# A change to a kernel

A Trainium2 kernel in raw Bass. Each change is traced through the code before it is run; then its result is given, and at the end why.

## The inputs

From the reference program:

~~~python
D_MODEL = 2048
BATCH = 1
SEQ = 256
DEPTH = 1
CHUNK = 64
Q_BLOCK = 128
SB_HEADS = 8
SB_HEAD_DIM = 128
D_SB = SB_HEADS * SB_HEAD_DIM
D_CONV = D_MODEL // 2
CONV_WIDTH = 31
D_FF = 4 * D_MODEL
EPS = 1e-6
IN_SPLITS = (D_SB, D_SB, D_SB, D_CONV, D_CONV, D_MODEL, D_MODEL)
D_IN = sum(IN_SPLITS)
MEM_LEN = 256
RMS_EPS = 1e-6
DN_HEAD_DIM = 128
DN_WIDTH = D_MODEL // 2
DN_HEADS = DN_WIDTH // DN_HEAD_DIM
DN_CONV = 4
DN_CHUNK = 64
RW_HEAD_DIM = 64
RW_WIDTH = D_MODEL - DN_WIDTH
RW_HEADS = RW_WIDTH // RW_HEAD_DIM
RW_DECAY_LORA = 64
RW_AAA_LORA = 64
RW_GATE_LORA = 128
RW_GN_EPS = 64e-5
DN_COLS = 4 * DN_WIDTH + 2 * DN_HEADS
RW_COLS = 3 * RW_WIDTH + RW_DECAY_LORA + RW_AAA_LORA + RW_GATE_LORA
IN_COLS = DN_COLS + RW_COLS
XA_HEADS = 4
XA_HEAD_DIM = 128
XA_WIDTH = XA_HEADS * XA_HEAD_DIM
FFN_HIDDEN = 4 * D_MODEL
_drawn_inputs = setup_inputs
def setup_inputs(seed=0):
    out = dict(first_inputs(seed))
    for name, value in second_inputs(seed + 1).items():
        if name != "x":
            out[name + "_2"] = value
    return out
def setup_inputs(seed=0):
    import zlib
    import numpy as np
    out = dict(_drawn_inputs(seed))
    spreads = {}
    factors = {'g_conv_ln': 3.865,
     'b_conv_ln': 4.654,
     'g_post_mix': 3.362,
     'g_pre_mlp': 3.772,
     'g_post_mlp': 4.06,
     'mix_norm_w_2': 4.854,
     'dn_norm_w_2': 64.0,
     'rw_w2_2': 64.0,
     'rw_a0_2': 5.393,
     'rw_a2_2': 5.964,
     'rw_k_k_2': 64.0,
     'rw_k_a_2': 8.0,
     'rw_ln_w_2': 175.908,
     'rw_ln_b_2': 200.0,
     'xa_norm_w_2': 42.911,
     'mem_norm_w_2': 43.053,
     'ffn_norm_w_2': 35.328,
     'final_norm_w_2': 21.082}
    for name, (base, spread) in spreads.items():
        noise = np.random.default_rng([zlib.crc32(name.encode()), seed]).standard_normal(out[name].shape)
        drawn = base * np.exp(spread * noise) if base else spread * noise
        out[name] = jnp.asarray(drawn.astype(out[name].dtype))
    for name, factor in factors.items():
        out[name] = (out[name] * factor).astype(out[name].dtype)
    return out
~~~

## The kernel

This version passes the check below. Parts that the changes do not touch are left out, as marked.

~~~python
from contextlib import ExitStack
import numpy as np
import concourse.bass as bass
from concourse import mybir
F32 = mybir.dt.float32
F32R = mybir.dt.float32r
ALU = mybir.AluOpType
ACT = mybir.ActivationFunctionType
AX = mybir.AxisListType
P = 128
T = 256
D = 2048
DT = D // P
EPS = 1e-6
PAD = 4
COLS = T + PAD
BW = 256
KG = 4
RING = 4
# ... lines 20 to 39 left out
LEVELS = 7
HALF = P // 2
# ... lines 42 to 47 left out
    before = (i[:, None] < i[None, :]).astype(np.float32)
# ... lines 49 to 65 left out
        self.k0, self.x_from, self.bias, self.tiles, self.norm = k0, x_from, bias, tiles, norm
# ... lines 67 to 69 left out
        self.groups = k // (P * self.kg)
        self.blocks = n // self.bw
        self.b0, self.s0, self.sum0, self.sq0 = plan.blocks, plan.slabs, plan.sums, plan.squares
# ... lines 73 to 87 left out
        self.sem, self.names, self.n = sem, names, 0
    def at(self, name, r=0):
        return r * len(self.names) + self.names.index(name) + 1
    def done(self, ins, name, r=0):
        self.n += 1
        assert self.at(name, r) == self.n, (name, r, self.names[(self.n - 1) % len(self.names)])
        ins.then_inc(self.sem, 1)
    def wait(self, eng, name, r=0):
        eng.wait_ge(self.sem, self.at(name, r))
class Plan:
    def __init__(self):
        self.blocks = self.slabs = self.sums = self.squares = self.halves = 0
        self.stages = []
def build_program(nc, a, out):
    plan = Plan()
    ctx = ExitStack()
    with ctx:
# ... lines 105 to 112 left out
        def sem(name):
            return ctx.enter_context(nc.semaphore(name))
        raw = at("raw", [P, RING, KG, BW], F32)
        hi = at("hi", [P, RING, KG, BW], F32R)
        lo = at("lo", [P, RING, KG, BW], F32R)
# ... lines 118 to 125 left out
        xb = at("xb", [P, DT, 2 * T], F32R)
        work_at = top[0]
        work = at("work", [P, 64, COLS], F32)
# ... lines 129 to 136 left out
        def const(name):
            return cst[:, CONSTS.index(name), :]
        def v1(name, i=0):
            return vec[:, V1[name] + i:V1[name] + i + 1]
        pg = ctx.enter_context(nc.psum_tensor("pg", [P, 2, 2, 2 * T], F32))
        p4 = ctx.enter_context(nc.psum_tensor("p4", [P, 4, 512], F32))
        ps = [p4[:, n] for n in range(4)]
        w_in = a["w_in"]
        TA, TB, TQ, TK, TV, TGS, TGC, TY = 0, 8, 16, 24, 32, 0, 40, 56
# ... lines 146 to 162 left out
        raw_in = [sem(f"raw_in{n}") for n in range(RING)]
        hi_ready = sem("hi_ready")
        lo_ready = sem("lo_ready")
        slab_used = sem("slab_used")
        half_out = sem("half_out")
        evacuated = sem("evacuated")
# ... lines 169 to 177 left out
        glu_sig, glu_u = sem("glu_sig"), sem("glu_u")
        att_z, att_zs, att_ln, att_sp, att_s, att_t = [sem("att_" + n) for n in ("z", "zs", "ln", "sp", "s", "t")]
        att_a, att_vt, att_o, att_hi, att_lo, att_vp = [sem("att_" + n) for n in ("a", "vt", "o", "hi", "lo", "vp")]
# ... lines 181 to 187 stand in the diff
        acc_turned, acc_added, acc_tile, acc_first = [sem("acc_" + n) for n in ("turned", "added", "tile", "first")]
        mem_sq, mem_sum, mem_rs, mem_hi, kv_out, kv_in = [sem(n) for n in ("mem_sq", "mem_sum", "mem_rs", "mem_hi",
                                                                           "kv_out", "kv_in")]
        MEM, MEM_SQ, MEM_SUM, MEM_RS, ADD_TMP = 32, 48, 50, 51, 52
        seq = {"dve": 0, "act": 0}
        def dve_link(ins):
            seq["dve"] += 1
            ins.then_inc(dve_seq, 1)
            nc.vector.wait_ge(dve_seq, seq["dve"])
# ... lines 197 to 200 left out
        def run_blocks(eng, n, unroll, body, after=None, each=None):
# ... lines 202 to 217 left out
        def load_weights(sp, g, part=0):
            w = g.w.rearrange("(k p) n -> p k n", p=P)
            def one(v, j):
                slot, turn, s = g.slab(v // g.unroll, v % g.unroll, j)
                k = g.k0 // P + j * KG
                sp.wait_ge(lo_ready, s + 1)
                sp.dma_start(raw[:, slot], w[:, k:k + KG, g.n0 + v * BW:g.n0 + (v + 1) * BW]).then_inc(raw_in[slot], 16)
# ... lines 225 to 231 left out
            def block(i, v):
                first = sp.snap(g.n0 + (i * g.unroll + v) * g.bw) if not isinstance(i, int) else g.n0 + (i * g.unroll + v) * g.bw
                for j in range(g.groups):
                    slot, turn, s = g.slab(i, v, j)
                    k = g.k0 // P + j * g.kg
                    sp.wait_ge(lo_ready, s + 1)
                    sp.dma_start(wide(raw[:, slot]) if g.tokens else raw[:, slot],
                                 w[:, k:k + g.kg, bass.ds(first, g.bw)]).then_inc(raw_in[slot], 16)
            run_blocks(sp, g.blocks, g.unroll, block)
        def split_hi_one(act, g, j):
            slot, turn, s = g.slab(0, 0, j)
            act.wait_ge(raw_in[slot], turn * 16 + 16)
            act.wait_ge(slab_used, s + 1)
            nc.scalar.activation(hi[:, slot], raw[:, slot], ACT.Copy).then_inc(hi_ready, 1)
        def split_lo_one(dve, g, j):
            slot, turn, s = g.slab(0, 0, j)
            dve.wait_ge(hi_ready, s + 1)
            nc.vector.tensor_tensor(lo[:, slot], raw[:, slot], hi[:, slot].bitcast(F32), ALU.subtract).then_inc(lo_ready, 1)
        def split_hi(act, g, i, v, each=None, left=0):
            for j in range(g.groups - left):
                slot, turn, s = g.slab(i, v, j)
                act.wait_ge(raw_in[slot], turn * 16 + 16)
                act.wait_ge(slab_used, s + 1)
                nc.scalar.activation(hi[:, slot, :, 0:g.tiles * P], raw[:, slot, :, 0:g.tiles * P], ACT.Copy).then_inc(hi_ready, 1)
                if each:
                    each()
        def take_half(act, g, i, v):
# ... lines 259 to 261 left out
            par = (g.b0 + v) % 2
            act.wait_ge(slab_used, g.slab(i, v, g.groups - 1)[2] + 1 + RING)
# ... lines 264 to 272 left out
        def gemm_act(act, g, after=None, follows=None, each=None, left=0, after_first=False):
# ... lines 274 to 285 left out
        def split_lo(dve, g, i, v, each=None, left=0):
            for j in range(g.groups - left):
                slot, turn, s = g.slab(i, v, j)
                dve.wait_ge(hi_ready, s + 1)
                wide_ = slice(0, g.tiles * P)
                nc.vector.tensor_tensor(lo[:, slot, :, wide_], raw[:, slot, :, wide_], hi[:, slot, :, wide_].bitcast(F32),
                                        ALU.subtract).then_inc(lo_ready, 1)
                if each:
                    each()
        def evacuate(dve, g, i, v):
            t = i * g.unroll + v
            par = (g.b0 + v) % 2
            into, tile, off = g.dst
            if g.tokens:
                dve.wait_ge(slab_used, g.slab(i, v, g.groups - 1)[2] + 1 + RING)
# ... lines 301 to 342 left out
            nc.vector.scalar_tensor_tensor(out=sq[:, :, :], in0=sq[:, :, :], scalar=0.0,
                                           in1=rs[:, None, :].to_broadcast([P, 2, T]), op0=ALU.max,
                                           op1=ALU.mult).then_inc(scaled, 1)
            dve.wait_ge(scaled, own_sq)
            nc.vector.tensor_tensor(sq[:, :, :], sq[:, :, :], sq[:, :, :], ALU.mult).then_inc(squared, 1)
            dve.wait_ge(squared, own_sq)
            nc.vector.tensor_copy(place, sq[:, :, :]).then_inc(rounded, 1)
# ... lines 350 to 362 stand in the diff
                after(n)
        def tokens_slab(pe, g, par, j, slot, s):
            first, last = j == 0, j == g.groups - 1
# ... lines 366 to 371 left out
            pe.wait_ge(lo_ready, s + 1 + RING)
# ... lines 373 to 376 left out
            ins.then_inc(slab_used, 1)
        def gemm_pe(pe, g, after=None, x_tiles=None, of=None, each=None, begun=0):
            def block(i, v, waits=False):
                par = (g.b0 + v) % 2
                k0 = begun if begun and not i and not v else 0
                pe.wait_ge(evacuated, g.b0 + i * g.unroll + v + 1)
                for j in range(g.groups):
                    slot, turn, s = g.slab(i, v, j)
# ... lines 385 to 387 left out
                    elif waits:
                        pe.wait_ge(x_ready, x_tiles + KG * (j + 1))
                    if g.tokens:
                        tokens_slab(pe, g, par, j, slot, s)
# ... lines 392 to 400 stand in the diff
                    pe.wait_ge(lo_ready, s + 1 + RING)
                    for t in range(g.tiles):
                        c = t * P
                        for k in range(k0, KG):
                            kk = g.x_from + j * KG + k
                            ins = nc.tensor.matmul(pg[:, par, t, 0:T], lhsT=lo[:, slot, k, c:c + P],
                                                   rhs=g.x[:, kk, 0:T], start=False,
                                                   stop=(j == g.groups - 1 and k == KG - 1))
                    ins.then_inc(slab_used, 1)
# ... lines 410 to 421 left out
        def first_act(act, j):
            act.wait_ge(resid_in[j], 16)
            for k in range(4 * j, 4 * j + 4):
                nc.scalar.activation(xb[:, k, 0:T], resid[:, k], ACT.Copy, scale=v1("g_pre_mix", k)).then_inc(first_hi, 1)
# ... lines 426 to 428 left out
        def first_dve(dve, j):
            for k in range(4 * j, 4 * j + 4):
                dve.wait_ge(first_hi, k + 1)
                nc.vector.scalar_tensor_tensor(out=xb[:, k, T:2 * T], in0=resid[:, k], scalar=v1("g_pre_mix", k),
                                               in1=xb[:, k, 0:T].bitcast(F32), op0=ALU.mult,
                                               op1=ALU.subtract).then_inc(x_ready, 1)
# ... lines 435 to 439 left out
        def norm_act(act, n, src, off, tile0, ready, k0=0):
# ... lines 441 to 490 left out
        def norm_pool(pool, n, each=None):
# ... lines 492 to 507 left out
        xm = small[:, 120:136]
# ... lines 509 to 518 left out
        def token_beside_act(act, g):
            def after(m):
# ... lines 521 to 546 left out
                ins = nc.vector.tensor_scalar(token_diag[:, t], const("ident"), token_inv[:, t:t + 1], None, ALU.mult)
# ... lines 548 to 599 left out
        def gained_beside_act(act, g, n, m, gain):
            def after(b):
# ... lines 602 to 626 left out
        def gained_beside_dve(dve, m, gain):
            def after(b):
# ... lines 629 to 633 left out
        def norm_pe(pe, n, k0=0, k1=DT):
# ... lines 635 to 662 left out
        def y_beside_act(act, g, e, n, weight):
            def after(m):
# ... lines 665 to 749 left out
        both = lambda name: const(name)[:, None, :].to_broadcast([P, 2, P])
        def att_pe(pe, m):
# ... lines 752 to 762 left out
            if m % 2 == 0:
# ... lines 764 to 772 left out
                nc.tensor.transpose(ps[2][:, 0:P], v[:, 0:P], const("ident"))
                nc.tensor.transpose(ps[2][:, P:T], v[:, P:T], const("ident")).then_inc(att_vp, 1)
# ... lines 775 to 780 left out
        def att_act(act, m):
            h = m // 2
            if m % 2 == 0 and h > 0:
                act.wait_ge(att_o, h)
                nc.scalar.activation(xb[:, h - 1, 0:T], ps[3][:, 0:T], ACT.Copy).then_inc(att_hi, 1)
            if h >= SB_H:
                return
            if m % 2 == 0:
# ... lines 789 to 791 left out
                nc.scalar.activation(vt[:, :, :], ps[2][:, 0:T].rearrange("p (a b) -> p a b", a=2),
                                     ACT.Copy).then_inc(att_vt, 1)
# ... lines 794 to 800 left out
        def att_dve(dve, m):
            h = m // 2
            if m % 2 == 0 and h > 0:
                dve.wait_ge(att_hi, h)
                nc.vector.tensor_tensor(xb[:, h - 1, T:2 * T], ps[3][:, 0:T], xb[:, h - 1, 0:T].bitcast(F32),
                                        ALU.subtract).then_inc(att_lo, 1)
            if h >= SB_H:
                return
            if m % 2 == 0:
# ... lines 810 to 814 left out
                dve_link(nc.vector.scalar_tensor_tensor(out=la[:, :], in0=zs[:, :], scalar=0.0, in1=la[:, :],
                                                        op0=ALU.max, op1=ALU.add))
                nc.vector.tensor_tensor(diag(la), diag(la), both("before"), ALU.mult).then_inc(att_sp, 1)
            else:
                dve.wait_ge(att_s, h + 1)
                dve_link(nc.vector.tensor_tensor(zs[:, :], zs[:, :], ps[1][:, 0:3 * P], ALU.subtract))
# ... lines 821 to 827 stand in the diff
            for c in range(c0, c1):
                ins = nc.tensor.matmul(ps[0][:, 0:T], lhsT=const("ones"), rhs=work[:, TY + c, PAD:COLS],
                                       start=(c == 0), stop=(c == 7))
# ... lines 831 to 839 left out
        def ln_act(act, m):
            if m == 0:
                act.wait_ge(ln_mid, 1)
                nc.scalar.activation(ln_tmp, conv_y, ACT.Square).then_inc(ln_sq, 1)
            if m == 2:
# ... lines 845 to 853 stand in the diff
            if m == 5:
                act.wait_ge(ln_f, 1)
                nc.scalar.activation(xb[:, 8:16, 0:T], conv_y, ACT.Copy).then_inc(ln_hi, 1)
        def ln_mid_dve(dve):
            dve.wait_ge(ln_sum, 1)
            nc.vector.scalar_tensor_tensor(out=conv_y, in0=ps[0][:, None, 0:T].to_broadcast([P, 8, T]),
                                           scalar=-1.0 / CV, in1=conv_y, op0=ALU.mult, op1=ALU.add).then_inc(ln_mid, 1)
        def ln_dve(dve, m):
            if m == 2:
# ... lines 863 to 875 stand in the diff
                                        ALU.subtract).then_inc(x_ready, 16)
        gates = lambda t0: work[:, t0:t0 + DT, PAD:COLS]
        def pair(x, m, a0=0, a1=T):
            return x[:, 2 * m:2 * m + 2, a0:a1]
        def gate_act(act, t0, m, done):
            nc.scalar.activation(pair(gates(t0), m), pair(gates(t0), m), ACT.Sigmoid).then_inc(done, 1)
        def merge_act(act, m):
            if m >= 0:
                act.wait_ge(merged, m + 1)
                nc.scalar.activation(pair(xa, m), pair(gates(TGS), m), ACT.Copy).then_inc(merged_hi, 1)
        def merge_dve(dve, m):
            if m >= 1:
                dve.wait_ge(merged_hi, m)
                nc.vector.tensor_tensor(pair(xa, m - 1, T, 2 * T), pair(gates(TGS), m - 1),
                                        pair(xa, m - 1).bitcast(F32), ALU.subtract).then_inc(x_ready, 2)
            if m < 8:
# ... lines 892 to 897 stand in the diff
            c = NV1 + V2[name] + i
            return vec[:, c:c + 1]
        w2in = a["w_in_2"]
        DQ, DK, DV, DZ, RR, RK, RV, RL, RG, GA, GB = 0, 8, 16, 24, 32, 40, 48, 56, 57, 58, 59
        g_dn = Gemm(plan, "dn", w2in, D, 0, 1024, xa, "normed", (work, DQ, PAD), norm=4)
        g_gab = Gemm(plan, "gab", w2in, D, 4096, BW, xa, "normed", (work, GA, PAD), tiles=1, norm=4)
# ... lines 904 to 907 left out
        g_rv = Gemm(plan, "rw v", w2in, D, 4112 + 2048, 1024, xa, "normed", (work, RV, PAD), norm=4)
        g_oa = Gemm(plan, "w_out dn", a["w_out_2"], D // 2, 0, D, xb, "add", (resid, 0, 0))
        g_ob = Gemm(plan, "w_out rw", a["w_out_2"], D // 2, 0, D, xb, "add", (resid, 0, 0), x_from=8, k0=D // 2)
        g_xq = Gemm(plan, "xa_q", a["xa_wq_2"], D, 0, 512, xa, "normed", (work, 8, PAD), norm=5)
        g_xo = Gemm(plan, "xa_o", a["xa_wo_2"], 512, 0, D, xb, "add", (resid, 0, 0))
# ... lines 913 to 921 left out
        slot = lambda name, n: over(name, [P, 8, P], "xb", 4096 * n)
# ... lines 923 to 951 left out
        rw_nm = [over(f"rw_nm{c}", [P, 8, HALF], "xa", 2048 * c) for c in range(2)]
# ... lines 953 to 955 left out
        rw_xx = over("rw_xx", [P, 2, 2, 4, HALF], "xa", 8192)
        rw_xt = over("rw_xt", [P, 8, P], "xa", 12288)
        rw_mat = {n: over("rw_" + n, [P, 8, P], "xa", 16384 + 4096 * i) for i, n in enumerate(("ba", "ka", "br", "kr"))}
        rw_g2 = over("rw_g2", [P, 1024], "xa", 20480)
        xs = over("xs", [P, 8, T], "work", 16 * COLS * 4)
        xp = over("xp", [P, 8, T], "work", 16 * COLS * 4 + 8192)
        xv = over("xv", [P, 4, 2, P], "work", 16 * COLS * 4 + 16384)
# ... lines 963 to 967 left out
        FOUR = {"a": (0, slice(0, 4)), "b": (1, slice(4, 8))}
        LOW, HIGH = slice(0, HALF), slice(HALF, P)
        half4 = lambda n: ps[n][:, 0:T].rearrange("p (b c) -> p b c", b=4)
        pair4 = lambda n: p4[:, 2 * n:2 * n + 2, T:2 * T].rearrange("p x (b c) -> p x b c", b=4)
        swapped = ((LOW, HIGH), (HIGH, LOW))
        def inverse_pe(pe, S, r, upper, nm, xx, tt):
            last = LEVELS - 1
            for l in range(LEVELS):
                for s_, (n, four) in FOUR.items():
                    if l < last:
                        (S.first if not l else S.pool or S.dve).wait(pe, f"m{l}{s_}", r)
                    if l:
                        S.dve.wait(pe, f"u{l - 1}{s_}", r)
# ... lines 981 to 990 left out
                                ins = nc.tensor.matmul(half4(2 * n)[h, m], lhsT=nm[0][h, 4 * n + m], rhs=const("ident")[h, h],
                                                       start=True, stop=True)
# ... lines 993 to 996 left out
                for s_, (n, four) in FOUR.items():
                    S.act.wait(pe, f"t{l}{s_}", r)
# ... lines 999 to 1011 left out
        def inverse_act(act, S, r, xx, tt, xt):
            yield
            for l in range(1, LEVELS):
                h = slice(0, P) if l + 1 < LEVELS else LOW
                for s_, (n, four) in FOUR.items():
                    S.pe.wait(act, f"t{l}{s_}", r)
                    if l > 1:
                        S.pe.wait(act, f"u{l - 1}{s_}", r)
                    S.act.done(nc.scalar.activation(tt[h, four], half4(2 * n)[h], ACT.Copy), f"t{l}{s_}", r)
                if l + 1 == LEVELS:
                    S.dve.wait(act, f"u{l - 1}b", r)
# ... lines 1023 to 1028 left out
        eye = masks[:, LEVELS - 1, None, :].to_broadcast([P, 4, HALF])
        def inverse_m0_dve(S, r, n_, nm):
            for s_, (n, four) in FOUR.items():
                S.first.done(nc.vector.tensor_tensor(nm[0][:, four], n_[:, four, LOW], mask(0), ALU.mult), f"m0{s_}", r)
        def inverse_x0_dve(dve, S, r, nm, xx):
            S.first.wait(dve, "m0b", r)
            for h, o in swapped:
# ... lines 1036 to 1044 stand in the diff
                        S.dve.done(nc.vector.tensor_tensor(nm[0][:, four], n_[:, four, LOW], mask(l + 1), ALU.mult),
                                   f"m{l + 1}{s_}", r)
                    if not l:
                        S.dve.done(nc.vector.tensor_tensor(xx[:, n, 0], eye, half4(2 * n), ALU.subtract), f"u0{s_}", r)
                yield
                if not l:
                    continue
                for s_, (n, four) in FOUR.items():
                    S.dve.wait(dve, f"u{l - 1}{s_}", r)
                    S.pe.wait(dve, f"u{l}{s_}", r)
                    if l < last:
                        ins = nc.vector.tensor_tensor(xx[:, n], xx[:, n], pair4(n), ALU.subtract)
                    else:
                        ins = nc.vector.tensor_scalar(xt[LOW, four, HIGH], half4(2 * n + 1)[LOW], -1.0, None, ALU.mult)
                    S.dve.done(ins, f"u{l}{s_}", r)
                yield
        class Trio:
            def __init__(self, name, pe, dve, act, pool=None):
                self.pool = Steps(sem(f"{name}_pool"), pool) if pool else None
                self.pe, self.dve, self.act = (Steps(sem(f"{name}_{e}"), x) for e, x in
                                               (("pe", pe), ("dve", dve), ("act", act)))
                self.first = self.dve
        all4 = p4[:, :, :].rearrange("p a (b c) -> p (a b) c", b=2)
        dn_tap, dn_acc, dn_sig, dn_silu = [sem("dn_" + n) for n in ("tap", "acc", "sig", "silu")]
# ... lines 1069 to 1158 left out
            L2.dve.done(nc.vector.tensor_tensor(k, k, l2_rn[:, 1:8:2], ALU.mult), "done", b)
# ... lines 1160 to 1240 left out
                nc.tensor.transpose(q2(0, n), col.to_broadcast([P, P]), const("ident"))
            for n, (hh, c) in enumerate(units):
                col = gt[:, 16 + 8 * c + H + hh:16 + 8 * c + H + hh + 1]
                ins = nc.tensor.transpose(q2(2, n), col.to_broadcast([P, P]), const("ident"))
# ... lines 1245 to 1262 left out
                ins = nc.tensor.transpose(q2(2, n), chunk(DV + H + hh, c), const("ident"))
# ... lines 1264 to 1266 left out
                ins = nc.tensor.transpose(q2(0, hh), chunk(DK + H + hh, 0), const("ident"))
# ... lines 1268 to 1300 left out
        def dn_act(act, r):
# ... lines 1302 to 1325 left out
            four = lambda n: ps[n].rearrange("p (b c) -> p b c", b=4)
# ... lines 1327 to 1406 left out
            DF.dve.done(nc.vector.tensor_tensor(dn_o, dn_o, work[:, DZ:DZ + 8, PAD:COLS], ALU.mult), "o2")
# ... lines 1408 to 1413 left out
            DF.dve.done(nc.vector.tensor_tensor(xb[:, 0:8, T:2 * T], dn_o, xb[:, 0:8, 0:T].bitcast(F32), ALU.subtract), "lo")
# ... lines 1415 to 1420 left out
        def step_of(gen):
            return lambda: next(gen, None)
# ... lines 1423 to 1430 left out
        lora_in, zeroed = sem("lora_in"), sem("zeroed")
        l_shifted, k_shifted, r_shifted, v_shifted = [sem(n + "_shifted") for n in "lkrv"]
# ... lines 1433 to 1437 left out
        def shift_dve(dve, g, first, shifted, m):
            dve.wait_ge(evacuated, g.b0 + m + 3)
            t0 = first + 2 * m
            dve_link(nc.vector.tensor_tensor(shift_d[:, :, :], work[:, t0:t0 + 2, PAD - 1:COLS - 1],
                                             work[:, t0:t0 + 2, PAD:COLS], ALU.subtract))
            for j in range(2):
                x = work[:, t0 + j, PAD:COLS]
                ins = nc.vector.scalar_tensor_tensor(out=x, in0=shift_d[:, j], scalar=v2("rw_mu_2", t0 - RR + j), in1=x,
                                                     op0=ALU.mult, op1=ALU.add)
            ins.then_inc(shifted, 1)
            dve.wait_ge(shifted, m + 1)
# ... lines 1449 to 1456 left out
                ins = nc.tensor.transpose(out[:, n * P:(n + 1) * P], chunk(RV + 2 * m + n // 2, n % 2), const("ident"))
# ... lines 1458 to 1570 left out
            RP.dve.done(nc.vector.tensor_tensor(rw_a[:, :, :], rw_a[:, :, :], rw_kk[:, :, :], ALU.mult), "ba")
# ... lines 1572 to 1598 left out
        MATS = [("ba", rw_a, rw_kk), ("ka", work[:, RK:RK + 8, PAD:COLS], rw_kk), ("br", rw_a, work[:, RR:RR + 8, PAD:COLS]),
                ("kr", work[:, RK:RK + 8, PAD:COLS], work[:, RR:RR + 8, PAD:COLS])]
        RW = Trio("rw", inv_pe, [x for x in inv_dve if x[0] == "u"], inv_act,
                  [f"m{l}{s_}" for l in range(1, LEVELS - 1) for s_ in "ab"] + ["br"])
        RW.first = Steps(sem("rw_first"), ["m0a", "m0b"])
# ... lines 1604 to 1614 left out
        def mat(pe, i, r):
            name, left, right = MATS[i]
            for hh, c in by_half:
# ... lines 1618 to 1622 left out
                o2 = o + 64 if i else o
# ... lines 1624 to 1629 left out
        def tail_values_pe(pe, r):
            ka, kr = rw_mat["ka"], rw_mat["kr"]
# ... lines 1632 to 1649 left out
        def tail_pe(pe, r):
            br = rw_mat["br"]
# ... lines 1652 to 1741 left out
        def ba_act(act, r, upper):
            ba, q = rw_mat["ba"], pgq(1) if r else quad(2)
            if not upper:
                RM.pe.wait(act, "ba", r)
                if r:
                    RW.pool.wait(act, f"m{LEVELS - 2}b", r - 1)
                    RW.first.wait(act, "m0b", r - 1)
                RM.act.done(nc.scalar.activation(ba[:, :, LOW], q[:, :, LOW], ACT.Copy), "ba", r)
            else:
                if r >= 2:
                    RW.pe.wait(act, f"t{LEVELS - 1}b", r - 2)
# ... lines 1753 to 1783 left out
        def rw_act(act, r, tails):
            for i, _ in enumerate(inverse_act(act, RW, r, rw_xx, rw_tt, rw_xt)):
# ... lines 1786 to 1791 left out
                if i == 7:
                    RM.pe.wait(act, "br", r)
# ... lines 1794 to 1801 left out
        def rw_dve(dve, r):
            masked = lambda name: (lambda o, i, p_, c_: nc.vector.tensor_tensor(
                o, i, const(name)[p_, None, c_].to_broadcast([64, 8, c_.stop - c_.start]), ALU.mult))
# ... lines 1805 to 1812 stand in the diff
                if i == 6:
                    RM.pe.wait(dve, "ka", r)
                    RM.dve.done(two_parts(masked("before"), "ka", pgq(0)), "ka", r)
                if i == 8:
                    RM.pe.wait(dve, "kr", r)
                    RM.dve.done(two_parts(masked("incl"), "kr", pgq(0)), "kr", r)
                if i == 10 and r < 3:
                    RM.act.wait(dve, "ba", r + 1)
                    RW.pe.wait(dve, f"t{LEVELS - 3}b", r)
                    inverse_m0_dve(RW, r + 1, rw_mat["ba"], rw_nm)
            if r == 3:
                for j in range(8):
                    ins = nc.vector.tensor_scalar(rw_bn[:, j], rw_bn[:, j], v2("rw_ln_b_2", j), None, ALU.add)
# ... lines 1826 to 1838 stand in the diff
                    elif r:
                        RW.pe.wait(pool, f"t{LEVELS - 2}{s_}", r - 1)
                    if l == 2:
                        RW.dve.wait(pool, f"u0{s_}", r)
                    RW.pool.done(nc.gpsimd.tensor_tensor(rw_nm[l % 2][:, four], rw_mat["ba"][:, four, LOW], mask(l),
                                                         ALU.mult), f"m{l}{s_}", r)
            RM.act.wait(pool, "br", r)
            br = rw_mat["br"]
# ... lines 1847 to 1875 left out
        def rwn_dve(dve):
# ... lines 1877 to 1892 left out
            RN.pe.wait(dve, "gate")
            RN.dve.done(nc.vector.tensor_tensor(rw_r, rw_r, all4, ALU.mult), "y4")
            yield from skip(3)
# ... lines 1896 to 1907 stand in the diff
                for m in range(2):
                    ins = nc.tensor.matmul(all4[:, 2 * h + m], lhsT=chunk(8 + h, m), rhs=work[:, h, PAD:COLS], start=True,
                                           stop=True)
            XA_.pe.done(ins, f"s{q}")
        def values_pe(pe):
            for n in range(8):
# ... lines 1914 to 1934 stand in the diff
            norm_total(pe, n)
            yield
            yield
            yield
            pe.wait_ge(kv_in, 16)
            scores_pe(pe, 0)
            yield
# ... lines 1942 to 1948 stand in the diff
            for t in range(2):
                for k in range(2):
                    nc.tensor.matmul(pg[:, g_xo.b0 % 2, t, :], lhsT=hi[:, slot, k, t * P:(t + 1) * P], rhs=xb[:, k, :],
                                     start=(k == 0), stop=False)
            pe.wait_ge(lo_ready, s + 1 + RING)
            for t in range(2):
                for k in range(2):
                    nc.tensor.matmul(pg[:, g_xo.b0 % 2, t, 0:T], lhsT=lo[:, slot, k, t * P:(t + 1) * P], rhs=xb[:, k, 0:T],
# ... lines 1957 to 1977 stand in the diff
            norm_root(act, n)
# ... lines 1979 to 2008 stand in the diff
            yield
# ... lines 2010 to 2023 stand in the diff
            assert V1["g_pre_mix"] == 0
            sp.dma_start(vec[:, 0:DT], a["vecs"][:, 0:DT]).then_inc(gain_in, 16)
            first = load_weights(sp, g_glu, 1)
# ... lines 2027 to 2040 left out
        def _(pool):
# ... lines 2042 to 2067 left out
            RN.dve.wait(pool, "lo")
            pool.dma_start(final_row[:, :, PAD:COLS], a["final_row"]).then_inc(final_in, 16)
        @block.scalar
        def _(act):
# ... lines 2072 to 2159 left out
            core = dn_core(act, gates_act, dn_act, dnf_act, rwp_act)
# ... lines 2161 to 2193 left out
        def _(dve):
# ... lines 2195 to 2292 left out
            core = dn_core(dve, gates_dve, dn_dve, dnf_dve, rwp_dve)
# ... lines 2294 to 2297 left out
            def after_k(m):
                if not m:
                    z_dve(dve, 3)
                    dve.wait_ge(z_done, 4)
                shift_dve(dve, g_rk, RK, k_shifted, m)
                if not m:
# ... lines 2304 to 2310 stand in the diff
            tail = rwn_dve(dve)
            gemm_dve(dve, g_oa, follows=g_ob, each=step_of(tail))
            rest_of(tail)
            gemm_dve(dve, g_ob, gained_beside_dve(dve, 3, xa_gain), follows=g_xq, left=2)
            for k in range(DT - 4, DT):
                if k == DT - 2:
                    split_lo_one(dve, g_xq, 2)
                gained_dve(dve, 3, xa_gain, k)
            split_lo_one(dve, g_xq, 3)
            gemm_dve(dve, g_xq, follows=g_xo, each=step_of(xat_beside_dve(dve)))
            xat_dve(dve)
            gemm_dve(dve, g_xo, gained_beside_dve(dve, 4, ffn_gain), follows=ff2[0], left=2)
            for k in range(DT - 4, DT):
                if k == DT - 2:
                    split_lo_one(dve, ff2[0], 2)
                gained_dve(dve, 4, ffn_gain, k)
            split_lo_one(dve, ff2[0], 3)
# ... lines 2328 to 2343 left out
        def _(pe):
# ... lines 2345 to 2389 left out
            core = dn_core(pe, gates_pe, dn_pe, dnf_pe, rwp_pe)
# ... lines 2391 to 2398 left out
            DF.dve.wait(pe, "lo")
            tail = rwn_pe(pe)
            gemm_pe(pe, g_oa, each=step_of(tail))
            rest_of(tail)
            RN.dve.wait(pe, "lo")
# ... lines 2404 to 2410 stand in the diff
                yield from skip(7)
                yield from resid_turn_pe(pe)
            gemm_pe(pe, ff2[0], x_tiles=128, each=step_of(ffn_steps()))
            for n, g in enumerate(ff2[1:]):
                gemm_pe(pe, g, of=None if n % 2 else ff2[n])
def kernel(**inputs):
# ... lines 2417 to 2420 left out
    def tiles(x):
# ... lines 2422 to 2444 left out
~~~

## The check

Each version is built for the chip and then run in the instruction-level simulator with its race detector on. The run must end, and the outputs must be finite and agree with the reference within bounds. A version can fail by a data race, a semaphore race, a deadlock, NaN or inf, wrong values, a read of memory that it has not written, or a refusal by the build. The simulator fills memory that was never written with NaN and refuses most reads of bytes that still belong to an earlier tile.

## Change 1, to the kernel above

~~~diff
--- before.py
+++ after.py
@@ -181,7 +181,7 @@
         conv_done, merged_hi, merged = sem("conv_done"), sem("merged_hi"), sem("merged")
         gate_sb, gate_cv = sem("gate_sb"), sem("gate_cv")
         ln_sum, ln_mid, ln_sq, ln_var, ln_std = [sem("ln_" + n) for n in ("sum", "mid", "sq", "var", "std")]
-        ln_y, ln_sig, ln_f, ln_hi = [sem("ln_" + n) for n in ("y", "sig", "f", "hi")]
+        ln_y, ln_z, ln_sig, ln_f, ln_hi = [sem("ln_" + n) for n in ("y", "z", "sig", "f", "hi")]
         out_weighted, out_act, out_dve, out_done = [sem("out_" + n) for n in ("weighted", "act", "dve", "done")]
         final_in = sem("final_in")
         masks_in, mem_in = sem("masks_in"), sem("mem_in")
@@ -350,13 +350,15 @@
             dve.wait_ge(rounded, own_sq)
             rest = into[:, bass.ds(tile + 2 * t, 2), T:2 * T]
             nc.vector.tensor_tensor(rest, sq[:, :, :], place.bitcast(F32), ALU.subtract).then_inc(evacuated, 1)
-        def gemm_dve(dve, g, after=None, follows=None, each=None, left=0):
+        def gemm_dve(dve, g, after=None, follows=None, each=None, left=0, ahead=None):
             def block(i, v):
                 split_lo(dve, g, i, v + 1, each)
                 evacuate(dve, g, i, v)
             run_blocks(dve, g.blocks - 1, g.unroll, block, after, each)
             if follows:
                 split_lo(dve, follows, 0, 0, each, left)
+            if ahead:
+                ahead()
             n = g.blocks - 1
             evacuate(dve, g, n // g.unroll, n % g.unroll)
             if after:
@@ -392,9 +394,14 @@
                         if each:
                             each()
                         continue
-                    for t in range(g.tiles):
+                    for k, t in [(k, t) for k in range(k0, KG) for t in range(2)] if k0 else []:
+                        if not t:
+                            XA_.dve.wait(pe, f"lo{k}")
+                        nc.tensor.matmul(pg[:, par, t, :], lhsT=hi[:, slot, k, t * P:(t + 1) * P], rhs=g.x[:, k, :],
+                                         start=False, stop=False)
+                    for t in range(0 if k0 else g.tiles):
                         c = t * P
-                        for k in range(k0, KG):
+                        for k in range(KG):
                             kk = g.x_from + j * KG + k
                             nc.tensor.matmul(pg[:, par, t, :], lhsT=hi[:, slot, k, c:c + P], rhs=g.x[:, kk, :],
                                              start=(j == 0 and k == 0), stop=False)
@@ -821,7 +828,7 @@
                 nc.vector.tensor_tensor(diag(zs), diag(zs), both("before_big"), ALU.add).then_inc(att_t, 1)
         CV = D // 2
         conv_y = work[:, TY:TY + 8, PAD:COLS]
-        ln_tmp = work[:, 16:24, PAD:COLS]
+        ln_tmp, ln_affine = work[:, 16:24, PAD:COLS], work[:, TK:TK + 8, PAD:COLS]
         def ln_sum_pe(pe, c0, c1):
             pe.wait_ge(conv_done, 1)
             pe.wait_ge(att_zs, SB_H)
@@ -845,9 +852,9 @@
                 act.wait_ge(ln_var, 1)
                 act_link(nc.scalar.activation(rs[:, :], ps[1][:, 0:T], ACT.Ln, scale=1.0 / CV, bias=EPS))
                 nc.scalar.activation(rs[:, :], rs[:, :], ACT.Exp, scale=-0.5).then_inc(ln_std, 1)
-            if m == 3:
+            if m in (3, 4):
                 act.wait_ge(ln_y, 1)
-                for c in range(8):
+                for c in range(4 * (m - 3), 4 * (m - 2)):
                     ins = nc.scalar.activation(work[:, 16 + c, PAD:COLS], work[:, TY + c, PAD:COLS], ACT.Sigmoid,
                                                scale=v1("g_conv_ln", c), bias=v1("b_conv_ln", c))
                 ins.then_inc(ln_sig, 1)
@@ -863,13 +870,16 @@
                 dve.wait_ge(ln_std, 1)
                 nc.vector.tensor_tensor(conv_y, conv_y, rs[:, None, :].to_broadcast([P, 8, T]),
                                         ALU.mult).then_inc(ln_y, 1)
+            if m == 3:
+                dve.wait_ge(ln_y, 1)
+                for c in range(8):
+                    ins = nc.vector.tensor_scalar(work[:, TK + c, PAD:COLS], work[:, TY + c, PAD:COLS],
+                                                  v1("g_conv_ln", c), v1("b_conv_ln", c), ALU.mult, ALU.add)
+                ins.then_inc(ln_z, 1)
             if m == 4:
-                dve.wait_ge(ln_sig, 1)
-                for c in range(8):
-                    ins = nc.vector.tensor_scalar(work[:, TY + c, PAD:COLS], work[:, TY + c, PAD:COLS],
-                                                  v1("g_conv_ln", c), v1("b_conv_ln", c), ALU.mult, ALU.add)
-                dve_link(ins)
-                nc.vector.tensor_tensor(conv_y, conv_y, ln_tmp, ALU.mult).then_inc(ln_f, 1)
+                dve.wait_ge(ln_sig, 2)
+                dve.wait_ge(ln_z, 1)
+                nc.vector.tensor_tensor(conv_y, ln_affine, ln_tmp, ALU.mult).then_inc(ln_f, 1)
             if m == 6:
                 dve.wait_ge(ln_hi, 1)
                 nc.vector.tensor_tensor(xb[:, 8:16, T:2 * T], conv_y, xb[:, 8:16, 0:T].bitcast(F32),
@@ -892,6 +902,8 @@
                 dve.wait_ge(evacuated, g_cvo.b0 + m + 3)
                 nc.vector.tensor_tensor(pair(gates(TGS), m), pair(gates(TGS), m), pair(gates(TGC), m),
                                         ALU.add).then_inc(merged, 1)
+        def last_slab(g):
+            return g.s0 + g.blocks * g.groups - 1
         def blocks_out(eng, g):
             eng.wait_ge(evacuated, g.b0 + g.blocks + 2)
         def v2(name, i=0):
@@ -1036,9 +1048,15 @@
                 ins = nc.vector.tensor_tensor(xx[o, :, 1], masks[h, LEVELS - 1, None, None, :].to_broadcast([HALF, 2, 4, HALF]),
                                               nm[0][h].rearrange("p (n m) c -> p n m c", n=2), ALU.subtract)
             dve_link(ins)
-        def inverse_dve(dve, S, r, n_, nm, xx, xt):
+        def inverse_first_dve(dve, S, r, xx):
+            for s_, (n, four) in FOUR.items():
+                S.pe.wait(dve, f"t0{s_}", r)
+                S.dve.done(nc.vector.tensor_tensor(xx[:, n, 0], eye, half4(2 * n), ALU.subtract), f"u0{s_}", r)
+        def inverse_dve(dve, S, r, n_, nm, xx, xt, begun=False):
             last = LEVELS - 1
-            for l in range(LEVELS):
+            if begun:
+                yield
+            for l in range(1 if begun else 0, LEVELS):
                 for s_, (n, four) in FOUR.items():
                     S.pe.wait(dve, f"t{l}{s_}", r)
                     if l + 1 < last and not S.pool:
@@ -1805,8 +1823,8 @@
             if r:
                 RW.act.wait(dve, "xt", r - 1)
                 inverse_x0_dve(dve, RW, r, rw_nm, rw_xx)
-            for i, _ in enumerate(inverse_dve(dve, RW, r, rw_mat["ba"], rw_nm, rw_xx, rw_xt)):
-                if not i and not r:
+            for i, _ in enumerate(inverse_dve(dve, RW, r, rw_mat["ba"], rw_nm, rw_xx, rw_xt, begun=not r)):
+                if i == 2 and not r:
                     shift_dve(dve, g_rv, RV, v_shifted, 3)
                 if i == 4 and not r:
                     RP.dve.done(nc.vector.tensor_tensor(rw_bn[:, 6:8], rw_bn[:, 6:8], rw_v[:, 6:8], ALU.mult), "bn3")
@@ -1826,13 +1844,20 @@
                 dve_link(ins)
         def rw_pool(pool, r):
             if not r:
-                blocks_out(pool, g_rv)
-                for m in ("ka", "br", "kr"):
-                    nc.gpsimd.memset(rw_mat[m][HIGH, :, LOW], 0.0)
-                nc.gpsimd.memset(rw_xt[HIGH, :, LOW], 0.0).then_inc(zeroed, 1)
+                pool.wait_ge(slab_used, last_slab(g_rv) + RING)
+                for z in (rw_mat["ka"], rw_xt):
+                    ins = nc.gpsimd.memset(z[HIGH, :, LOW], 0.0)
+                ins.then_inc(zeroed, 1)
                 pool.wait_ge(zeroed, 1)
             RM.act.wait(pool, "ba", r)
             for l in range(1, LEVELS - 1):
+                if l == 2 and not r:
+                    RW.pool.wait(pool, "m1b", r)
+                    pool.wait_ge(slab_used, last_slab(g_rv) + 1 + RING)
+                    for m in ("br", "kr"):
+                        ins = nc.gpsimd.memset(rw_mat[m][HIGH, :, LOW], 0.0)
+                    ins.then_inc(zeroed, 1)
+                    pool.wait_ge(zeroed, 2)
                 for s_, (n, four) in FOUR.items():
                     if l > 1:
                         RW.pe.wait(pool, f"t{l - 2}{s_}", r)
@@ -1896,12 +1921,13 @@
             RN.act.wait(dve, "hi")
             RN.dve.done(nc.vector.tensor_tensor(xb[:, 8:16, T:2 * T], rw_r, xb[:, 8:16, 0:T].bitcast(F32), ALU.subtract),
                         "lo")
-        XA_ = Trio("xat", ["s0", "v", "p0", "s1", "o0", "p1", "o1"],
-                   ["nmax0", "div0", "p0", "nmax1", "lo0", "div1", "p1", "lo1"],
-                   ["exp0", "v", "exp1", "hi0", "hi1"])
+        XA_ = Trio("xat", ["s0", "v", "p0", "p1", "s1", "o0", "o1", "p2", "o2", "p3", "o3"],
+                   ["nmax0", "div0", "div1", "p0", "p1", "nmax1", "lo0", "lo1", "div2", "p2", "div3", "p3", "lo2", "lo3"],
+                   ["exp0", "exp1", "v", "hi0", "hi1", "exp2", "exp3", "hi2", "hi3"])
         four = lambda q: slice(4 * q, 4 * q + 4)
+        two = lambda h: slice(2 * h, 2 * h + 2)
         heads = lambda q: (2 * q, 2 * q + 1)
-        xo_psum = lambda q: pg[:, 1, q].rearrange("p (h t) -> p h t", h=2)
+        xo_psum = lambda h: pg[:, 1, h % 2, h // 2 * T:h // 2 * T + T]
         def scores_pe(pe, q):
             pe.wait_ge(evacuated, g_xq.b0 + q + 1 + 2)
             for h in heads(q):
@@ -1914,21 +1940,18 @@
                 ins = nc.tensor.transpose(p4[:, 2 + n // 4, (n % 4) * P:(n % 4 + 1) * P], chunk(4 + n // 2, n % 2),
                                           const("ident"))
             XA_.pe.done(ins, "v")
-        def turn_pe(pe, q):
-            XA_.dve.wait(pe, f"div{q}")
+        def turn_pe(pe, h):
+            XA_.dve.wait(pe, f"div{h}")
             for kh in range(2):
-                for h in heads(q):
-                    for m in range(2):
-                        ins = nc.tensor.transpose(all4[:, 4 * q + 2 * kh + h % 2, m * P:(m + 1) * P],
-                                                  xs[:, 2 * h + m, kh * P:(kh + 1) * P], const("ident"))
-            XA_.pe.done(ins, f"p{q}")
-        def outputs_pe(pe, q):
-            XA_.dve.wait(pe, f"p{q}")
-            for h in heads(q):
-                for kh in range(2):
-                    ins = nc.tensor.matmul(xo_psum(q)[:, h % 2], lhsT=xv[:, h, kh], rhs=xp[:, 4 * q + 2 * kh + h % 2],
-                                           start=(kh == 0), stop=(kh == 1))
-            XA_.pe.done(ins, f"o{q}")
+                for m in range(2):
+                    ins = nc.tensor.transpose(all4[:, 2 * h + kh, m * P:(m + 1) * P], xs[:, 2 * h + m, kh * P:(kh + 1) * P],
+                                              const("ident"))
+            XA_.pe.done(ins, f"p{h}")
+        def outputs_pe(pe, h):
+            XA_.dve.wait(pe, f"p{h}")
+            for kh in range(2):
+                ins = nc.tensor.matmul(xo_psum(h), lhsT=xv[:, h, kh], rhs=xp[:, 2 * h + kh], start=(kh == 0), stop=(kh == 1))
+            XA_.pe.done(ins, f"o{h}")
         def xat_beside_pe(pe, n):
             yield
             yield
@@ -1942,7 +1965,7 @@
             values_pe(pe)
             yield
         def begin_xo_pe(pe):
-            XA_.dve.wait(pe, "lo0")
+            XA_.dve.wait(pe, "lo1")
             pe.wait_ge(evacuated, g_xo.b0 + 1)
             slot, turn, s = g_xo.slab(0, 0, 0)
             pe.wait_ge(hi_ready, s + 1)
@@ -1957,21 +1980,25 @@
                                      start=False, stop=False)
         def xat_pe(pe):
             turn_pe(pe, 0)
+            turn_pe(pe, 1)
             XA_.act.wait(pe, "v")
             scores_pe(pe, 1)
             outputs_pe(pe, 0)
+            outputs_pe(pe, 1)
             begin_xo_pe(pe)
-            turn_pe(pe, 1)
-            outputs_pe(pe, 1)
-        def xat_exp(act, q):
-            XA_.dve.wait(act, f"nmax{q}")
-            for i in range(4 * q, 4 * q + 4):
+            turn_pe(pe, 2)
+            outputs_pe(pe, 2)
+            turn_pe(pe, 3)
+            outputs_pe(pe, 3)
+        def xat_exp(act, h):
+            XA_.dve.wait(act, f"nmax{h // 2}")
+            for i in range(2 * h, 2 * h + 2):
                 ins = nc.scalar.activation(xs[:, i], all4[:, i], ACT.Exp, scale=XA_D ** -0.5, bias=xm[:, i:i + 1],
                                            accum_out=xm[:, 8 + i:9 + i])
-            XA_.act.done(ins, f"exp{q}")
-        def xat_hi(act, q):
-            XA_.pe.wait(act, f"o{q}")
-            XA_.act.done(nc.scalar.activation(xb[:, 2 * q:2 * q + 2, 0:T], xo_psum(q), ACT.Copy), f"hi{q}")
+            XA_.act.done(ins, f"exp{h}")
+        def xat_hi(act, h):
+            XA_.pe.wait(act, f"o{h}")
+            XA_.act.done(nc.scalar.activation(xb[:, h, 0:T], xo_psum(h), ACT.Copy), f"hi{h}")
         def xat_beside_act(act, n):
             yield
             yield
@@ -1979,30 +2006,34 @@
             yield
             yield
             xat_exp(act, 0)
+            xat_exp(act, 1)
             XA_.pe.wait(act, "v")
             XA_.act.done(nc.scalar.activation(xv[:, :, :, :].rearrange("p h m d -> p (h m) d"), quad(2), ACT.Copy), "v")
             yield
         def xat_act(act):
-            xat_exp(act, 1)
-            xat_hi(act, 0)
-            xat_hi(act, 1)
+            for h in (0, 1):
+                xat_hi(act, h)
+            for h in (2, 3):
+                xat_exp(act, h)
+            for h in (2, 3):
+                xat_hi(act, h)
         def xat_max(dve, q):
             XA_.pe.wait(dve, f"s{q}")
             dve_link(nc.vector.tensor_reduce(xm[:, four(q)], all4[:, four(q)], AX.X, ALU.max))
             XA_.dve.done(nc.vector.tensor_scalar(xm[:, four(q)], xm[:, four(q)], -XA_D ** -0.5, None, ALU.mult), f"nmax{q}")
-        def xat_div(dve, q):
-            inverse = xm[:, 8 + 4 * q:12 + 4 * q]
-            XA_.act.wait(dve, f"exp{q}")
+        def xat_div(dve, h):
+            inverse = xm[:, 8 + 2 * h:10 + 2 * h]
+            XA_.act.wait(dve, f"exp{h}")
             dve_link(nc.vector.reciprocal(inverse, inverse))
-            XA_.dve.done(nc.vector.tensor_tensor(xs[:, four(q)], xs[:, four(q)], inverse[:, :, None].to_broadcast([P, 4, T]),
-                                                 ALU.mult), f"div{q}")
-        def xat_turned(dve, q):
-            XA_.pe.wait(dve, f"p{q}")
-            XA_.dve.done(nc.vector.tensor_copy(xp[:, four(q)], all4[:, four(q)]), f"p{q}")
-        def xat_lo(dve, q):
-            XA_.act.wait(dve, f"hi{q}")
-            XA_.dve.done(nc.vector.tensor_tensor(xb[:, 2 * q:2 * q + 2, T:2 * T], xo_psum(q),
-                                                 xb[:, 2 * q:2 * q + 2, 0:T].bitcast(F32), ALU.subtract), f"lo{q}")
+            XA_.dve.done(nc.vector.tensor_tensor(xs[:, two(h)], xs[:, two(h)], inverse[:, :, None].to_broadcast([P, 2, T]),
+                                                 ALU.mult), f"div{h}")
+        def xat_turned(dve, h):
+            XA_.pe.wait(dve, f"p{h}")
+            XA_.dve.done(nc.vector.tensor_copy(xp[:, two(h)], all4[:, two(h)]), f"p{h}")
+        def xat_lo(dve, h):
+            XA_.act.wait(dve, f"hi{h}")
+            XA_.dve.done(nc.vector.tensor_tensor(xb[:, h, T:2 * T], xo_psum(h), xb[:, h, 0:T].bitcast(F32),
+                                                 ALU.subtract), f"lo{h}")
         def xat_beside_dve(dve):
             yield
             yield
@@ -2010,14 +2041,19 @@
             yield
             xat_max(dve, 0)
             xat_div(dve, 0)
+            xat_div(dve, 1)
             yield
         def xat_dve(dve):
-            xat_turned(dve, 0)
+            for h in (0, 1):
+                xat_turned(dve, h)
             xat_max(dve, 1)
-            xat_lo(dve, 0)
-            xat_div(dve, 1)
-            xat_turned(dve, 1)
-            xat_lo(dve, 1)
+            for h in (0, 1):
+                xat_lo(dve, h)
+            for h in (2, 3):
+                xat_div(dve, h)
+                xat_turned(dve, h)
+            for h in (2, 3):
+                xat_lo(dve, h)
         block = ctx.enter_context(nc.Block())
         @block.sync
         def _(sp):
@@ -2304,7 +2340,8 @@
                     shift_dve(dve, g_rl, RL, l_shifted, 0)
             gemm_dve(dve, g_rk, after_k, follows=g_rr, each=step_of(core))
             gemm_dve(dve, g_rr, lambda m: shift_dve(dve, g_rr, RR, r_shifted, m), follows=g_rv, each=step_of(core))
-            gemm_dve(dve, g_rv, lambda m: shift_dve(dve, g_rv, RV, v_shifted, m) if m < 3 else None, follows=g_oa, each=step_of(core))
+            gemm_dve(dve, g_rv, lambda m: shift_dve(dve, g_rv, RV, v_shifted, m) if m < 3 else None, follows=g_oa, each=step_of(core),
+                     ahead=lambda: inverse_first_dve(dve, RW, 0, rw_xx))
             rest_of(core)
             for r in range(4):
                 rw_dve(dve, r)
@@ -2404,7 +2441,6 @@
             gemm_pe(pe, g_ob)
             gemm_pe(pe, g_xq, x_tiles=112, each=step_of(xat_beside_pe(pe, 5)))
             xat_pe(pe)
-            XA_.dve.wait(pe, "lo1")
             gemm_pe(pe, g_xo, each=lambda: None, begun=2)
             def ffn_steps():
                 yield from total_later(pe, 6, 4)
~~~

### Trace

1. Hunks in order.
 - A semaphore `ln_z` is added.
 - `gemm_dve` gains `ahead`, called after `split_lo(follows)` and before the last `evacuate`.
 - `gemm_pe` with `begun`: hi matmuls run k-outer, each k behind `XA_.dve` `lo{k}`.
 - `ln_affine` names work tiles 24..31. The sigmoid is split over m=3 and m=4, and the affine moves to m=3.
 - `last_slab` is added.
 - `inverse_first_dve` is added, and `inverse_dve` gains `begun`.
 - `rw_dve` shifts v part 3 at i==2 instead of i==0.
 - `rw_pool` splits its memsets into two parts gated by `slab_used`.
 - Cross attention is cut per head: step lists, `xo_psum`, turn/outputs/exp/hi/div/lo.
 - g_rv passes `ahead`; the wait on `lo1` before `gemm_pe(g_xo)` is removed.

2. Layer norm. Does DVE write tiles 24..31 while attention keys are still read? The square at m=0 already overwrites the queries in 16..23, behind `ln_mid`, itself behind `ln_sum`, whose PE side waits `att_zs` SB_H. Keys are consumed with queries in the score product. Printed neighbours are TV/MEM at 32, TGS 0..15, TGC 40..55 and TY 56..63, so 24..31 overlaps none of them. The destinations of concurrent GEMMs on left-out lines are not shown.

3. Semaphores there. ACT m=3 does c=0..3 and `ln_sig` becomes 1; m=4 does c=4..7 and it becomes 2. DVE m=3 waits its own `ln_y` 1, writes tiles 24..31, and `ln_z` becomes 1. DVE m=4 waits `ln_sig` 2 and `ln_z` 1, then overwrites conv_y, whose readers (all sigmoids, all affines) are finished. Could DVE m=4 waiting for ACT m=4 form a cycle? Block 5's split needs block 3's slabs used and block 4's `take_half` needs block 4's, and block 4's lo was made before DVE's m=3 callback. No printed wait in ACT m=4 needs DVE's m=4. ACT m=5 waits `ln_f`, one step later.

4. Per-head step orders against `Steps.done`.
 - PE: s0, v, then turn 0, 1, s1, o0, o1, p2, o2, p3, o3. This equals the list.
 - DVE: nmax0, div0, div1, p0, p1, nmax1, lo0, lo1, div2, p2, div3, p3, lo2, lo3. Equal.
 - ACT: exp0, exp1, v, hi0, hi1, exp2, exp3, hi2, hi3. Equal.
 No assertion fires in these.

5. Does that triple cycle? PE s1 needs div1 and ACT v; o0 needs DVE p0; ACT hi0 needs o0; DVE nmax1 needs s1, and lo0 needs hi0. ACT exp2 needs nmax1, already issued before lo0. PE `begin_xo_pe` needs lo1, which needs hi1, which needs o1. DVE div2 needs exp2, which follows hi1. Then turn2, p2, o2, turn3, p3, o3 chain forward. Acyclic.

6. PSUM of p4: `all4` index 2h+kh is exactly bank h. Turn 0 writes bank 0 after div0 (after exp0 read it) while ACT exp1 may read bank 1, a separate bank. DVE copy p0 reads bank 0 while turn 1 writes bank 1. Scores 1 write banks 2 and 3 after ACT `v` emptied them. Turn 2 writes bank 2 while exp3 reads bank 3, and turn 3 waits div3.

7. PSUM of pg: head 0 takes pg[1,0] columns 0:256, head 1 pg[1,1] 0:256, heads 2 and 3 the upper halves. Head 2's start=True clears bits across head 0's bank. By the Trainium skill's PSUM page `first_mm` clears bits and not data, and head 0's group is closed. Could o2 collide with a read of head 0? o2 is issued after `XA_.dve.wait(pe, "lo1")`, so hi0, hi1, lo0 and lo1 reads are finished. ACT hi1 (bank 1) beside DVE lo0 (bank 0) are different banks. The first write into pg[1] follows scores 1, which waits `evacuated` g_xq.b0+4, both g_xq blocks out.

8. Operands: xs[:, 2h+m], xp[:, 2h+kh], and `xm[:, 8+2h:10+2h]` against accumulators 8+i with i=2h, 2h+1. All match. The output product is 128x128 by 128x256 into 256 columns. The broadcast is [P,2,T], equal to `two(h)`.

9. g_xo start. K=512 gives one group. `begin_xo_pe` does k=0,1 for both t; `gemm_pe` does k=2 behind lo2 and k=3 behind lo3, both t, start=False. Then the lo product takes k=2,3 of each t with stop at the end, after `begin_xo_pe` did lo k=0,1. Nothing is doubled or missed. For later blocks k0=0 and the full loop runs. Does block 1 overwrite pg[1] before lo3 reads it? Block 0 waited lo3 on PE first, so no.

10. Pool memsets. xa rows are 2048 bytes per k. rw_xt at 12288 covers k 6,7; ba 8,9; ka 10,11; br 12,13; kr 14,15. `slab_used` starts at RING, since ACT's wait is s+1 and the finished value is s+1+RING. `last_slab + RING` therefore means slab j=2 done, k up to 11, which covers xt and ka. `last_slab + 1 + RING` means j=3 done, which covers br and kr. The TensorE page of the Trainium skill says matmuls complete in order, so the count speaks for earlier reads. m1 writes rw_nm[1] in k 1, also free. The first waits `zeroed` 1 and the second 2, each met by a single increment. Pool step `br` and later m-steps follow the second memset wait, so a reader behind them is covered.

11. Early u0. It waits `t0{s}`, then writes rw_xx in k 4,5. If PE issues t0 after its g_rv loop, t0 implies those reads are over. Step counts: u0a and u0b come first in RW.dve, and `begun=True` restarts at l=1. Its yield indices match the old ones (old i=0 followed l=0; new i=0 is the bare yield), so i==4, 6, 8, 10 keep their meaning.

12. Can t0 wait for something DVE now does later? DVE's last g_rv evacuation, `rest_of(core)` and v shift 3 all come after u0. Of DVE's GEMM work, PE's last g_rv block needs only evacuation of block 1 (value b0+4) and lo slabs already made. Whether `core` is exhausted on DVE by then, and whether r=0's x0 precedes u0, lies in left-out lines. The placement after the follows slabs' `each` calls is consistent with exhaustion, but nothing printed shows it.

13. Did u0 or pool m1 stand in for "g_rv evacuated" to some consumer? PE later puts ka and kr products in pgq(0), apparently part of pg. PE's wait before the first of them is left out, so no fault can be drawn. v shift 3 itself waits `evacuated` b0+6, and DVE's evacuation now precedes it. It runs after u1, so PE must not require v_shifted 4 before u1; that line is left out as well, while its consumer bn3 stays at i==4.

14. Weighing: every printed chain closes. The riskiest new access is head 2's output into the bank holding head 0, closed by `XA_.dve.wait(pe, "lo1")`. The early u0 with the delayed last evacuation is the remaining doubt, a deadlock or pg race if unseen lines disagree. The forecast is a pass.

Verdict before the run: it passes the check (chance of passing: 70 in 100).

### Result

The version passed the check. It also gave the right result on a Trainium2 chip.

## Why change 1 passed

A near version failed with a data race:

~~~text
PsumBankConflict: PSUM bank conflict (core 0): PE WRITE(pg) and the earlier Activation READ(pg) both use PSUM bank 2, partitions 0-31, and nothing orders them: the earlier instruction is Activation instruction #1379 and engine PE is only synchronized with Activation instructions through #1378.
Prior Instruction I-6595 : ACT Activation wait:S[evacuated]>=161 out=[dt.float32@half_52_set:[[512, 128], [1, 512]]] in=[dt.float32@pg_set+1280:[[2048, 128], [512, 2], [1, 256]], 0, 1, 0] func=ActivationFunctionType.Copy  update:S[half_out]++1
[cut]
~~~

From that version to this one:

~~~diff
--- before.py
+++ after.py
@@ -1922,5 +1922,5 @@
             RN.dve.done(nc.vector.tensor_tensor(xb[:, 8:16, T:2 * T], rw_r, xb[:, 8:16, 0:T].bitcast(F32), ALU.subtract),
                         "lo")
-        XA_ = Trio("xat", ["s0", "v", "p0", "p1", "o0", "s1", "o1", "p2", "o2", "p3", "o3"],
+        XA_ = Trio("xat", ["s0", "v", "p0", "p1", "s1", "o0", "o1", "p2", "o2", "p3", "o3"],
                    ["nmax0", "div0", "div1", "p0", "p1", "nmax1", "lo0", "lo1", "div2", "p2", "div3", "p3", "lo2", "lo3"],
                    ["exp0", "exp1", "v", "hi0", "hi1", "exp2", "exp3", "hi2", "hi3"])
@@ -1983,6 +1983,6 @@
             turn_pe(pe, 1)
             XA_.act.wait(pe, "v")
+            scores_pe(pe, 1)
             outputs_pe(pe, 0)
-            scores_pe(pe, 1)
             outputs_pe(pe, 1)
             begin_xo_pe(pe)
@@ -2045,5 +2045,6 @@
             yield
         def xat_dve(dve):
-            xat_turned(dve, 1)
+            for h in (0, 1):
+                xat_turned(dve, h)
             xat_max(dve, 1)
             for h in (0, 1):
@@ -2354,6 +2355,5 @@
                 gained_dve(dve, 3, xa_gain, k)
             split_lo_one(dve, g_xq, 3)
-            gemm_dve(dve, g_xq, follows=g_xo, each=step_of(xat_beside_dve(dve)),
-                     ahead=lambda: xat_turned(dve, 0))
+            gemm_dve(dve, g_xq, follows=g_xo, each=step_of(xat_beside_dve(dve)))
             xat_dve(dve)
             gemm_dve(dve, g_xo, gained_beside_dve(dve, 4, ffn_gain), follows=ff2[0], left=2)
~~~

The easiest place to break is head 0's output. `outputs_pe(pe, 0)` writes `xo_psum(0)`, `pg[:, 1, 0, 0:T]`, the bank of g_xq's last block. `scores_pe(pe, 1)` comes first on PE and waits `evacuated` for `g_xq.b0 + 1 + 1 + 2`, i.e. `g_xq.b0 + 4`: both blocks out. `xat_turned(dve, 0)` is also issued only after `gemm_dve(dve, g_xq, ...)`, so after its last `evacuate`.

The near version put `outputs_pe(pe, 0)` before `scores_pe(pe, 1)` and ran `xat_turned(dve, 0)` as `ahead`, before that last `evacuate`. Then p0 no longer implied the evacuation. The blamed Activation read updates `half_out` and starts at `pg_set+1280` = 1024 + 256, the second half of each bank of `pg[:, 1]`. It spans two banks, the first being bank 2. PE was synchronized only through #1378, and the read is #1379. The printed part of the message names no PE instruction; the head 0 product is the write to that bank which the near version put ahead of the wait in `scores_pe(pe, 1)`. Different columns do not help.

The deciding rule is in the message and in the Trainium skill's PSUM page: two engines on one bank and quadrant must be ordered. That page gives `PSUM_COLLISION` on trn2; the near version on a chip is not run.

The trace in hindsight. Step 7 decided it: "The first write into pg[1] follows scores 1, which waits `evacuated` g_xq.b0+4". Recounted, 512 columns over BW 256 give two blocks, and 1+1+2 = 4. Step 14 instead ranked head 2's write as riskiest, while the near fault concerns the reuse of that bank after g_xq. Steps 2, 12 and 13 rested on left-out lines: GEMM destinations, whether `core` is exhausted, and PE's wait before the ka and kr products. The pass settles these for the simulator, and the chip run gave the right result.

To carry over. When attention products reuse a PSUM bank that a GEMM block has just filled, and the change reorders PE calls or moves a DVE step ahead of the last evacuation, check that PE has waited for that block's evacuation before its first write to the bank, even at other columns.
